# A change to a kernel

A Trainium2 kernel in Tile. Each change is traced through the code before it is run; then its result is given, and at the end why.

## The inputs

From the reference program:

~~~python
D_MODEL = 1024
BATCH = 1
SEQ = 256
DEPTH = 1
CONV_DIM = 512
CONV_GROUPS = 8
CONV_K = 3
HGRN_HEADS = 4
HGRN_DK = 128
HGRN_DV = 128
HGRN_FDIM = HGRN_HEADS * HGRN_DK
HGRN_VDIM = HGRN_HEADS * HGRN_DV
CHUNK = 32
N_BRANCH = 2
IN_COL_SIZES = (CONV_DIM, CONV_DIM, CONV_DIM,
                HGRN_FDIM, HGRN_FDIM, HGRN_FDIM, HGRN_VDIM, HGRN_VDIM,
                D_MODEL, D_MODEL)
IN_COLS = 3 * CONV_DIM + 3 * HGRN_FDIM + 2 * HGRN_VDIM + N_BRANCH * D_MODEL
N_EXPERTS = 32
TOP_K = 4
D_FF = D_MODEL
SWIGLU_ALPHA = 1.702
SWIGLU_LIMIT = 7.0
MOE_BLOCK = 256
DN_ALPHA = (2.0 * DEPTH) ** 0.25
DN_BETA = (8.0 * DEPTH) ** -0.25
LN_EPS = 1e-5
RMS_EPS = 1e-6
kernel_name = "hybrid_conv_hgrn2_moe_deepnorm_encoder"
_drawn_inputs = setup_inputs
def setup_inputs(seed: int = 0) -> dict:
    key = jax.random.key(seed)
    ks = jax.random.split(key, 20)
    f32 = jnp.float32
    def nrm(k, shape, s):
        return jax.random.normal(k, shape, f32) * s
    return {
        "x": nrm(ks[0], (BATCH, SEQ, D_MODEL), 1.0),
        "w_in": nrm(ks[1], (DEPTH, D_MODEL, IN_COLS), D_MODEL ** -0.5),
        "conv_w": nrm(ks[2], (DEPTH, CONV_K, CONV_DIM), CONV_K ** -0.5),
        "p_a": nrm(ks[3], (DEPTH, CONV_DIM, D_MODEL), CONV_DIM ** -0.5),
        "hgrn_lb_logits": nrm(ks[4], (2, DEPTH + 1, HGRN_FDIM), 0.3),
        "hgrn_norm_w": 1.0 + nrm(ks[5], (DEPTH, HGRN_VDIM), 0.02),
        "p_b": nrm(ks[6], (DEPTH, HGRN_VDIM, D_MODEL), HGRN_VDIM ** -0.5),
        "w_o": nrm(ks[7], (DEPTH, D_MODEL, D_MODEL), D_MODEL ** -0.5 * DN_BETA),
        "ln1_g": 1.0 + nrm(ks[8], (DEPTH, D_MODEL), 0.02),
        "ln1_b": nrm(ks[9], (DEPTH, D_MODEL), 0.02),
        "w_router": nrm(ks[10], (DEPTH, D_MODEL, N_EXPERTS), D_MODEL ** -0.5),
        "b_router": nrm(ks[11], (DEPTH, N_EXPERTS), 0.01),
        "w1": nrm(ks[12], (DEPTH, N_EXPERTS, D_MODEL, 2 * D_FF), D_MODEL ** -0.5),
        "b1": nrm(ks[13], (DEPTH, N_EXPERTS, 2 * D_FF), 0.01),
        "w2": nrm(ks[14], (DEPTH, N_EXPERTS, D_FF, D_MODEL), D_FF ** -0.5 * DN_BETA),
        "b2": nrm(ks[15], (DEPTH, N_EXPERTS, D_MODEL), 0.01),
        "ln2_g": 1.0 + nrm(ks[16], (DEPTH, D_MODEL), 0.02),
        "ln2_b": nrm(ks[17], (DEPTH, D_MODEL), 0.02),
    }
def setup_inputs(seed=0):
    import zlib
    import numpy as np
    out = dict(_drawn_inputs(seed))
    spreads = {}
    factors = {'hgrn_lb_logits': 5.659,
     'hgrn_norm_w': 8.0,
     'b_router': 3.28,
     'b1': 8.0,
     'b2': 8.0,
     'ln2_g': 2.857,
     'ln2_b': 2.874}
    for name, (base, spread) in spreads.items():
        noise = np.random.default_rng([zlib.crc32(name.encode()), seed]).standard_normal(out[name].shape)
        drawn = base * np.exp(spread * noise) if base else spread * noise
        out[name] = __import__('jax').numpy.asarray(drawn.astype(out[name].dtype))
    for name, factor in factors.items():
        out[name] = (out[name] * factor).astype(out[name].dtype)
    return out
~~~

## The kernel

This version passes the check below. Parts that the changes do not touch are left out, as marked.

~~~python
from contextlib import ExitStack
import concourse.bass as bass
import concourse.tile as tile
from concourse import mybir
from concourse._compat import with_exitstack
from concourse.bass import ds
from concourse.masks import make_identity
F32 = mybir.dt.float32
BF16 = mybir.dt.bfloat16
I32 = mybir.dt.int32
U32 = mybir.dt.uint32
F32R = mybir.dt.float32r
AF = mybir.ActivationFunctionType
OP = mybir.AluOpType
AX = mybir.AxisListType
P = 128
T = 256
NT = T // P
DM = 1024
NK = DM // P
NH = 4
CH = 32
NCH = T // CH
NE = 32
TOPK = 4
DFF = 1024
CAP = 64
OFF = 1024.0
NA, NB, NC_, ND = 4, 9, 4, 4
DN_ALPHA = 2.0 ** 0.25
LIMIT = 7.0
SW_ALPHA = 1.702
LN_EPS = 1e-5
RMS_EPS = 1e-6
@with_exitstack
def encoder(ctx: ExitStack, tc: tile.TileContext, x, w_in, conv_w, p_a, lbl, norm_w, p_b, w_o, ln1_g, ln1_b,
# ... lines 37 to 40 left out
    w_r, w1, b1, w2, b2 = w_r[0], w1[0], b1[0], w2[0], b2[0]
    out = out[0]
    mm = nc.tensor.matmul
    H2 = 2 * P
    const = ctx.enter_context(tc.tile_pool(name="const", bufs=1))
    psum = ctx.enter_context(tc.tile_pool(name="psum", bufs=4, space=bass.MemoryType.PSUM))
    chunks_a = ctx.enter_context(tc.tile_pool(name="chunks_a", bufs=NA, side="right"))
    mix_ctx = ExitStack()
    m1 = mix_ctx.enter_context(tc.tile_pool(name="operands", bufs=1))
    sp = mix_ctx.enter_context(tc.tile_pool(name="split", bufs=3))
    m2_ctx = ExitStack()
    mp = m2_ctx.enter_context(tc.tile_pool(name="mixer", bufs=1))
    rt = ctx.enter_context(tc.tile_pool(name="routing", bufs=1, side="right"))
    chunks_b = ctx.enter_context(tc.tile_pool(name="chunks_b", bufs=NB, side="right"))
    chunks_c = ctx.enter_context(tc.tile_pool(name="chunks_c", bufs=NC_, side="right"))
    def bank(tag, name):
        return psum.tile([P, 512], F32, name=name, tag=tag, bufs={"a": 3, "b": 5}[tag])
    def rows_chunk(src, k, pool=chunks_a, cuts=1):
        ck = pool.tile([P, 2048], F32, name="ck")
        if k == 1:
            nc.sync.dma_start(ck, src)
            return ck
        v, src = ck.rearrange("p (k f) -> p k f", k=k), src.rearrange("(k p) f -> p k f", p=P)
        for i in range(cuts):
            ks = slice(i * k // cuts, (i + 1) * k // cuts)
            nc.sync.dma_start(v[:, ks], src[:, ks])
        return v
    xs = const.tile([P, NT, DM], F32, name="xs")
    nc.sync.dma_start(xs[:, 0, :], x[0:P, :])
    nc.sync.dma_start(xs[:, 1, :], x[P:T, :])
    xh = m1.tile([P, NK, T], F32R, name="xh", tag="xh")
    xl = m1.tile([P, NK, T], F32R, name="xl", tag="xl")
    yah = m1.tile([P, 4, T], F32R, name="yah", tag="yah")
    yal = m1.tile([P, 4, T], F32R, name="yal", tag="yal")
    ybh = m1.tile([P, 4, T], F32R, name="ybh", tag="ybh")
    ybl = m1.tile([P, 4, T], F32R, name="ybl", tag="ybl")
    NR = 64
    rows = mp.tile([NR, P], F32, name="rows")
    def load_rows():
        nc.sync.dma_start(rows[0:16, :], lbl.rearrange("a l (h d) -> (a l h) d", d=P))
        nc.sync.dma_start(rows[16:28, :], conv_w.rearrange("k (j d) -> (k j) d", d=P))
        nc.sync.dma_start(rows[28:32, :], norm_w.rearrange("a (h d) -> (a h) d", d=P))
        nc.sync.dma_start(rows[32:40, :], ln1_g.rearrange("a (k d) -> (a k) d", d=P))
        nc.sync.dma_start(rows[40:48, :], ln1_b.rearrange("a (k d) -> (a k) d", d=P))
        nc.sync.dma_start(rows[48:56, :], ln2_g.rearrange("a (k d) -> (a k) d", d=P))
        nc.sync.dma_start(rows[56:64, :], ln2_b.rearrange("a (k d) -> (a k) d", d=P))
    ident = const.tile([P, P], F32, name="ident")
    make_identity(nc, ident)
    mhalf = const.tile([P, 2], F32, name="mhalf")
    nc.vector.memset(mhalf, -0.5)
    seg = mp.tile([P, 2 * T], F32, name="seg")
    nc.vector.memset(seg, 1.0)
    nc.vector.memset(seg.rearrange("p (c t) -> p c t", t=CH)[:, :, 0:1], 0.0)
    smask_f = mp.tile([P, 2, NT, CH], F32, name="smask_f")
# ... lines 95 to 101 left out
    smask = mp.tile([P, 2, NT, CH], U32, name="smask")
    nc.vector.tensor_copy(smask, smask_f)
    tri = const.tile([P, P], BF16, name="tri")
# ... lines 105 to 109 left out
    ones_sq = const.tile([P, P], BF16, name="ones_sq")
    nc.vector.memset(ones_sq, 1.0)
    iota_e = const.tile([P, NE], F32, name="iota_e")
    nc.gpsimd.iota(iota_e, pattern=[[1, NE]], base=0, channel_multiplier=0, allow_small_or_imprecise_dtypes=True)
    iota_s = const.tile([P, CAP], F32, name="iota_s")
    nc.gpsimd.iota(iota_s, pattern=[[1, CAP]], base=-int(OFF), channel_multiplier=0,
                   allow_small_or_imprecise_dtypes=True)
    ones_row = const.tile([1, P], F32, name="ones_row")
    nc.vector.memset(ones_row, 1.0)
    stack = const.tile([P, NE], F32, name="stack")
# ... lines 120 to 122 left out
    sel = const.tile([96, NE], BF16, name="sel")
    nc.vector.tensor_copy(sel, stack[0:96, :])
    cols = const.tile([P, NR], F32, name="cols")
# ... lines 126 to 128 left out
    g1c, b1c, g2c, b2c = cols[:, 32:40], cols[:, 40:48], cols[:, 48:56], cols[:, 56:64]
    lb = mp.tile([P, 2, NH], F32, name="lb")
    oml = mp.tile([P, 2, NH], F32, name="oml")
    noml = mp.tile([P, 2, NH], F32, name="noml")
    def constants():
# ... lines 134 to 137 left out
        lmax = mp.tile([P, 2, NH], F32, name="lmax")
        nc.vector.tensor_max(lmax, lg4[:, :, 0], lg4[:, :, 1])
        lex = mp.tile([P, 2, 2, NH], F32, name="lex")
# ... lines 141 to 144 left out
        lsum = mp.tile([P, 2, NH], F32, name="lsum")
# ... lines 146 to 151 left out
    def mm3(dst, pairs, start, stop):
        todo = [(st[a], mv[b]) for a, b in ((0, 0), (0, 1), (1, 0)) for st, mv in pairs]
        for i, (st, mv) in enumerate(todo):
            mm(dst, st, mv, start=start and i == 0, stop=stop and i == len(todo) - 1, skip_group_check=True)
    def two_parts(hi, lo, src):
        nc.scalar.copy(hi, src)
        nc.vector.tensor_tensor(lo, src, hi, op=OP.subtract)
    assert (NB, NC_) == (9, 4)
    hold_c = [chunks_c.tile([P, 2048], F32, name="ck") for _ in range(NC_)]
# ... lines 161 to 166 left out
    hold = [chunks_b.tile([P, 2048], F32, name="ck") for _ in range(NB)]
# ... lines 168 to 170 left out
    kt = lf
# ... lines 172 to 175 left out
    gs = mp.tile([P, 2, 2, NCH], F32, name="gs")
    gr = mp.tile([P, 2, 2, NCH], F32, name="gr")
    vs = rt.tile([P, 2, NT, 2, P], F32, name="v", tag="xg")
    cfs = rt.tile([P, 2, 2, NT, CH], F32, name="cf", tag="oneh", bufs=2)
    ybs = [rt.tile([P, NT, P], F32, name="yb", tag=t, bufs=n) for t, n in (("oneh", 2), ("oh", 1))]
# ... lines 181 to 183 left out
    op_, held = [], []
    steps, loads, loaded = [], [], []
    later, tasks, parts, last_use = [], [], {}, {}
    def add_load(load):
        loads.append(load)
        return len(loads) - 1
    def add_step(ck, view, shape, products, after=None, tiles=None):
        last_use[ck] = len(steps)
        steps.append((ck, view, shape, products, after, tiles))
    def load_on(n):
        while len(loaded) < len(loads) and (len(loaded) < NA or last_use[len(loaded) - NA] < n):
            loaded.append(loads[len(loaded)]())
    def split(n):
        ck, view, shape, _, _, tiles = steps[n]
        src = view(loaded[ck])
        if tiles:
            hi, lo = tiles()
        else:
            hi = sp.tile([P] + shape, F32R, name="hi")
            lo = sp.tile([P] + shape, F32R, name="lo")
        nc.scalar.copy(hi, src)
        nc.vector.tensor_tensor(lo, src, hi, op=OP.subtract)
        parts[n] = (hi, lo)
    ahead, PF = [], [8, 10, 26, 29, 34, 37, 39, 40, 42, 43, 47, 53, 58, 58]
    pools = {"a": chunks_a, "b": chunks_b, "c": chunks_c}
    ring = "b" * NB + "c" * NC_ + "a" * NA + "d" * ND
    turn = [0]
    def slot():
        turn[0] += 1
        return pools[ring[(turn[0] - 1) % len(ring)]]
    def load_w1_part(e, k):
        return rows_chunk(w1[e, k * P:(k + 1) * P, :], 1, slot())
    def load_w2_part(e, q):
        return rows_chunk(w2[e, 2 * q * P:(2 * q + 2) * P, :], 2, slot())
    def load_ahead():
        e, j = divmod(len(ahead), NK + 4)
        ahead.append(load_w1_part(e, j) if j < NK else load_w2_part(e, j - NK))
    def run(first, last):
        for n in range(first, last):
# ... lines 223 to 232 left out
            for i in range(2):
# ... lines 234 to 236 left out
                for t in list(tasks):
                    if n + i / 2 >= t[0] and (2 * n + i) % t[2] == 0 and next(t[1], "end") == "end":
                        tasks.remove(t)
    def project(c0, after, natural=False):
        state = {}
        def half(h):
            def products(w, i):
                if h == 0 and i == 0:
                    state["ps"] = bank("a", "pj").rearrange("p (i f) -> p i f", i=2)
                pv = state["ps"]
                s = slice(i * P, (i + 1) * P)
                if natural:
                    pairs = [((xh[:, k, s], xl[:, k, s]), (w[0][:, k - 4 * h, :], w[1][:, k - 4 * h, :]))
                             for k in range(4 * h, 4 * h + 4)]
                else:
                    pairs = [((w[0][:, k - 4 * h, s], w[1][:, k - 4 * h, s]), (xh[:, k, :], xl[:, k, :]))
                             for k in range(4 * h, 4 * h + 4)]
                mm3(pv[:, i, :], pairs, h == 0 and i == 0, h == 1)
            return products
        ck = add_load(lambda: rows_chunk(w_in[:, c0:c0 + H2], NK, cuts=2 if c0 == 1536 else 1))
# ... lines 257 to 259 left out
    def got_q(p):
        def f(ps):
            hs = slice(2 * p, 2 * p + 2)
            nc.scalar.activation(qT[:, hs, :], ps, AF.Sigmoid)
            later.append(lambda: nc.vector.tensor_mul(qT[:, hs, :], qT[:, hs, :], ps))
        return f
    def got_f(p, d):
        def f(ps):
            nc.scalar.activation(sig[p][:, d], ps, AF.Sigmoid)
        return f
    def got_i(p):
        def f(ps):
            nc.scalar.copy(vs[:, p], ps.rearrange("p n (h e) -> p n h e", h=2))
        return f
# ... lines 274 to 300 left out
        at = lambda i: [dec[:, d].rearrange("p (h c t) -> p h c t", h=2, t=CH)[:, :, :, i if d == 0 else CH - 1 - i]
                        for d in range(2)]
# ... lines 303 to 313 left out
        nc.scalar.activation(flat(kt), flat(xx), AF.Exp, scale=-1.0)
# ... lines 315 to 323 left out
    def head(h):
        p, h2 = h // 2, h % 2
        v, qp, dg, kn, S, yb = vs[:, p], xxs[p], dgs[:, h2], kns[:, h2], Ss[h2], ybs[h2]
# ... lines 327 to 347 left out
        for tt in range(NT):
# ... lines 349 to 368 left out
        for tt in range(NT):
# ... lines 370 to 377 left out
        ss = mp.tile([P, NT], F32, name="ss", bufs=2)
        for tt in range(NT):
# ... lines 380 to 382 left out
        rs = mp.tile([P, NT], F32, name="rs", bufs=2)
        nc.gpsimd.tensor_tensor(rs, ss, mhalf[:, 0:NT], op=OP.pow)
        yield
        for tt in range(NT):
# ... lines 387 to 389 left out
        for tt in range(NT):
# ... lines 391 to 396 left out
    def got_c(p):
        def f(ps):
            nc.scalar.copy(cc, ps)
            nc.gpsimd.memset(z[:, :, 0:1], 0.0)
            nc.gpsimd.memset(z[:, :, T + 1:T + 2], 0.0)
        return f
    def got_h(p):
        def f(ps):
            nc.vector.tensor_mul(z[:, :, 1:T + 1], cc, ps)
            def conv():
                for i in range(2):
                    j = 2 * p + i
                    nc.scalar.activation(cc[:, i], z[:, i, 0:T], AF.Copy, scale=taps[:, 0, j:j + 1])
                    for n in (1, 2):
                        nc.vector.scalar_tensor_tensor(cc[:, i], z[:, i, n:n + T], taps[:, n, j:j + 1], cc[:, i],
                                                       op0=OP.mult, op1=OP.add)
            later.append(conv)
        return f
    def got_b(p):
        def f(ps):
            nc.vector.tensor_mul(cc, cc, ps)
            later.append(lambda: two_parts(yah[:, 2 * p:2 * p + 2, :], yal[:, 2 * p:2 * p + 2, :], cc))
        return f
    def got_g(p):
        def f(ps):
            hs = slice(2 * p, 2 * p + 2)
            nc.scalar.activation(gwT[:, hs, :], ps, AF.Sigmoid)
            def silu():
                for i in range(2):
                    h = 2 * p + i
                    nc.vector.scalar_tensor_tensor(gwT[:, h, :], gwT[:, h, :], nw[:, h:h + 1], ps[:, i, :],
                                                   op0=OP.mult, op1=OP.mult)
            later.append(silu)
        return f
    def got_gate(q, i):
        return lambda ps: nc.scalar.activation(sg[q][:, i], ps, AF.Sigmoid)
    wr = const.tile([P, NK, NE], F32, name="wr")
    br_col = mp.tile([NE, 1], F32, name="br_col")
    bsp = const.tile([96, 2 * DM], BF16, name="bsp")
    rrow = const.tile([P, 2, NE], F32, name="rrow")
    def load_small():
        nc.sync.dma_start(wr, w_r.rearrange("(k p) e -> p k e", p=P))
        nc.sync.dma_start(br_col, b_r.rearrange("a e -> e a"))
        yield
    def biases():
        def load(src):
            bf = half_of(8, len(bfs) % 2)[0:96]
            for r in range(3):
                nc.sync.dma_start(bf[r * NE:(r + 1) * NE, :], src)
            return bf
# ... lines 447 to 459 left out
    def router_constants():
# ... lines 461 to 467 left out
        rcol = mp.tile([P, 2], F32, name="rcol")
# ... lines 469 to 482 left out
        def products(wp, jj):
            if jj == 0:
                state["ps"] = bank("a", "ab").rearrange("p (i t) -> p i t", i=2)
            s = slice(jj * P, (jj + 1) * P)
            mm3(state["ps"][:, jj, :], [((wp[0][:, k, s], wp[1][:, k, s]), (yh[:, k, :], yl[:, k, :]))
                                        for k in range(4)], jj == 0, True)
        def after():
            nc.vector.tensor_mul(sg[q][:, i], sg[q][:, i], state["ps"])
            if i:
                nc.vector.tensor_tensor(sg[q][:, 0], sg[q][:, 0], sg[q][:, 1], op=OP.add)
                two_parts(mxh[:, 2 * q:2 * q + 2, :], mxl[:, 2 * q:2 * q + 2, :], sg[q][:, 0])
        add_step(branch_ck[i], lambda ck: ck[:, :, (q % 2) * H2:(q % 2 + 1) * H2], [4, H2], products, after)
    branch_ck = {}
    def out_step(k):
        if k % 2 == 0:
            branch_ck["o"] = add_load(lambda: rows_chunk(w_o[k * P:(k + 2) * P, :], 2))
        def products(w, tt):
            if k >= 4:
                if tt:
                    held.append((k, w))
                return
            if k == 0 and tt == 0:
                op_.extend([bank("b", f"op{n}{i}") for i in range(2)] for n in range(NT))
            for i in range(2):
                c, s = slice(i * 512, (i + 1) * 512), slice(tt * P, (tt + 1) * P)
                mm3(op_[tt][i], [((mxh[:, k, s], mxl[:, k, s]), (w[0][:, c], w[1][:, c]))], k == 0, False)
        tiles = None
        if k >= 6:
            tags = ("yah", "yal") if k == 6 else ("ybh", "ybl")
            tiles = lambda: [m1.tile([P, 1024], F32R, name=f"wo{k}{i}", tag=t) for i, t in enumerate(tags)]
# ... lines 513 to 539 left out
    ENG = {mybir.EngineType.SP, mybir.EngineType.PE, mybir.EngineType.Activation, mybir.EngineType.DVE,
           mybir.EngineType.Pool}
    with tc.manual_schedule(engines=ENG):
# ... lines 543 to 546 left out
        for tt in range(NT):
# ... lines 548 to 555 left out
        mxh = m1.tile([P, NK, T], F32R, name="mxh", tag="xh")
        mxl = m1.tile([P, NK, T], F32R, name="mxl", tag="xl")
# ... lines 558 to 560 left out
    run(n_br + 4, n_br + NK)
    def wo_part(tt, i, part):
        c, s = slice(i * 512, (i + 1) * 512), slice(tt * P, (tt + 1) * P)
        for k, w in part:
            mm3(op_[tt][i], [((mxh[:, k, s], mxl[:, k, s]), (w[0][:, c], w[1][:, c]))], False, k == NK - 1)
    def moe_tile(n):
        shape, dt, bufs = {"g": ([P, 512], F32, 1), "s": ([P, 512], F32, 1), "a": ([P, 512], F32, 1),
                           "aT": ([P, 4, P], F32, 1), "gT": ([P, 2, NT, P], F32, 1),
                           "ys0": ([P, 512], F32, 1), "ys1": ([P, 512], F32, 1),
                           "gated": ([P, NT, 3, CAP], F32, 1), "xg": ([P, NK, 2 * CAP], F32, 1),
                           "oneh": ([P, NT, 2, CAP], F32, 2)}[n]
        return (rt if n in ("xg", "oneh") else ep).tile(shape, dt, name=n, tag=n, bufs=bufs)
    def swiglu(gl, ln):
        g, s, a = moe_tile("g"), moe_tile("s"), moe_tile("a")
        nc.vector.tensor_scalar(g, gl, LIMIT, None, op0=OP.min)
        nc.scalar.activation(s, g, AF.Sigmoid, scale=SW_ALPHA)
        nc.vector.tensor_tensor(g, g, s, op=OP.mult)
        nc.vector.tensor_scalar(a, ln, LIMIT, -LIMIT, op0=OP.min, op1=OP.max)
        nc.vector.scalar_tensor_tensor(a, a, 1.0, g, op0=OP.add, op1=OP.mult)
        return a
    def bias_mm(dst, e, lo, n=512, start=True, **kw):
        mm(dst, sel[:, e:e + 1].to_broadcast([96, CAP]), bsp[:, lo:lo + n], start=start, stop=False, **kw)
    def first_layer(e, xg, c1, aT=None):
        e2 = e % 2
        hb = [bank("a", f"hb{i}") for i in range(2)]
        for i in range(2):
            for ct in range(2):
                bias_mm(hb[i][ct * 64:(ct + 1) * 64, :], e, i * DFF + ct * 512)
        yield
        for k, i in [(k, i) for k in range(NK - 2) for i in range(2)] + [(k, i) for i in range(2) for k in (6, 7)]:
            if (k, i) == (2, 0):
                yield
            for ct in range(2):
                lo = i * DFF + ct * 512
                mm(hb[i][ct * 64:(ct + 1) * 64, :], xg[:, k, e2 * CAP:(e2 + 1) * CAP], c1[k][:, lo:lo + 512],
                   start=False, stop=k == NK - 1)
        a = swiglu(hb[0], hb[1])
        yield
        tp = bank("a", "atp")
        for j in range(4):
            nc.tensor.transpose(tp[:, j * P:(j + 1) * P], a[:, j * P:(j + 1) * P], ident)
        if aT is None:
            aT = moe_tile("aT")
        nc.scalar.copy(aT, tp.rearrange("p (j s) -> p j s", j=4))
        yield aT
    def norm_factors(stats, tag):
        nf = rt.tile([P, 4], F32, name=f"nf{tag}")
        mu, var, ve, rs = (nf[:, i:i + 1] for i in range(4))
        nc.vector.bn_aggr(nf[:, 0:2], stats)
        nc.vector.tensor_scalar(ve, var, LN_EPS, None, op0=OP.add)
        nc.gpsimd.tensor_tensor(rs, ve, mhalf[:, 0:1], op=OP.pow)
        return mu, rs
    zn = xs
    msk = rt.tile([P, NT, NE], BF16, name="msk")
    mx = rt.tile([P, NT, 8], F32, name="mx")
    oh = rt.tile([P, NT * TOPK, NE], F32, name="oh", tag="oh")
    pos = const.tile([P, NT, NE], F32, name="pos")
    oneh0 = moe_tile("oneh")
    g0 = [None, None]
    def gather0(tt, ks=range(NK)):
        for k in ks:
            if tt == 0 and k % 4 == 0:
                g0[k // 4] = bank("b", f"g0{k}")
            mm(g0[k // 4][:, k % 4 * P:(k % 4 + 1) * P], zn[:, tt, k * P:(k + 1) * P],
               oneh0[:, tt].rearrange("p e s -> p (e s)"), start=tt == 0 and k % 4 == 0, stop=tt == 1,
               skip_group_check=True)
    def route(tt):
        hT = rt.tile([P, NK, P], F32, name="hT", tag="xg")
        st = rt.tile([P, 2, 6], F32, name=f"st1{tt}")
        for i in range(2):
            s = slice(i * 512, (i + 1) * 512)
            nc.vector.scalar_tensor_tensor(zn[:, tt, s], xs[:, tt, s], DN_ALPHA, op_[tt][i], op0=OP.mult, op1=OP.add)
            nc.vector.bn_stats(st[:, i, :], zn[:, tt, s])
            if i:
                mu, rs = norm_factors(st, f"1{tt}")
                nm = rt.tile([P, 2], F32, name=f"nm{tt}")
                nc.vector.tensor_scalar(nm[:, 0:1], mu, -1.0, None, op0=OP.mult)
            yield
            tp = bank("a", "htp")
            for k4 in range(4):
                k = i * 4 + k4
                nc.tensor.transpose(tp[:, k4 * P:(k4 + 1) * P], zn[:, tt, k * P:(k + 1) * P], ident)
            nc.scalar.copy(hT[:, i * 4:i * 4 + 4, :], tp.rearrange("p (k t) -> p k t", k=4))
            if i == 0:
                yield
        yield
        rp = bank("a", "rp")
        for k in range(NK):
            g = k % 4
            mm(rp[g * NE:(g + 1) * NE, 0:P], wr[:, k, :], hT[:, k, :], start=k < 4, stop=k >= 4)
        r4 = rt.tile([P, P], F32, name="r4")
        nc.vector.tensor_copy(r4, rp[:, 0:P])
        nc.vector.tensor_scalar(nm[:, 1:2], nm[:, 0:1], rs, None, op0=OP.mult)
        yield
        lp = bank("a", "lp")[:, 0:NE]
        mm(lp, r4, stack, start=True, stop=True)
        lg = rt.tile([P, NE], F32, name="lg")
        nc.vector.scalar_tensor_tensor(lg, rrow[:, 1, :], nm[:, 0:1], lp, op0=OP.mult, op1=OP.add)
        nc.vector.scalar_tensor_tensor(lg, lg, rs, rrow[:, 0, :], op0=OP.mult, op1=OP.add)
        for i in range(2):
            s = slice(i * 512, (i + 1) * 512)
            nc.scalar.activation(zn[:, tt, s], zn[:, tt, s], AF.Identity, bias=nm[:, 1:2], scale=rs)
        ix = rt.tile([P, 8], U32, name="ix")
        nc.vector.max(mx[:, tt, :], lg)
        nc.vector.max_index(ix, mx[:, tt, :], lg)
        ixf = rt.tile([P, TOPK], F32, name="ixf")
        nc.vector.tensor_copy(ixf, ix[:, 0:TOPK])
        oht = oh[:, tt * TOPK:(tt + 1) * TOPK, :]
        nc.vector.tensor_tensor(oht, iota_e[:, None, :].to_broadcast([P, TOPK, NE]),
                                ixf[:, :, None].to_broadcast([P, TOPK, NE]), op=OP.is_equal)
        with nc.allow_low_precision("zeros and ones"):
            nc.vector.tensor_reduce(msk[:, tt, :], oht.rearrange("p k e -> p e k"), axis=AX.X, op=OP.add)
        yield
        pp = bank("a", "pp")[:, 0:NE]
        if tt:
            mm(pp, ones_sq, msk[:, 0, :], start=True, stop=False)
        mm(pp, tri, msk[:, tt, :], start=tt == 0, stop=True)
        nc.vector.tensor_copy(pos[:, tt, :], pp)
        nc.vector.tensor_tensor(oneh0[:, tt], iota_s[:, None, :].to_broadcast([P, 2, CAP]),
                                pos[:, tt, 0:2, None].to_broadcast([P, 2, CAP]), op=OP.is_equal)
        yield
    with tc.manual_schedule(engines={mybir.EngineType.PE, mybir.EngineType.DVE}):
        r0, r1 = route(0), route(1)
        wo_part(0, 0, held)
# ... lines 685 to 712 left out
    def gathered(gp, xg, kk):
        for k4 in range(4):
            k = 4 * kk + k4
            src = gp[:, k4 * P:(k4 + 1) * P]
            if kk:
                nc.scalar.activation(xg[:, k, :], src, AF.Identity, bias=b1c[:, k:k + 1], scale=g1c[:, k:k + 1])
            else:
                nc.vector.tensor_scalar(xg[:, k, :], src, g1c[:, k:k + 1], b1c[:, k:k + 1], op0=OP.mult, op1=OP.add)
    mix_ctx.close()
    ep = ctx.enter_context(tc.tile_pool(name="experts", bufs=1, reuse_waits="tile"))
    pools["d"] = ctx.enter_context(tc.tile_pool(name="chunks_d", bufs=ND, side="right", reuse_waits="tile"))
    acc = ep.tile([P, NT, DM], F32, name="acc")
# ... lines 725 to 727 left out
    gt = const.tile([P, NT, NE], F32, name="gt")
    gov = const.tile([P, NT, NE], F32, name="gov")
    over_i = const.tile([1, 1], I32, name="over_i")
    def gates():
        e4 = rt.tile([P, NT, TOPK], F32, name="e4")
        nc.vector.tensor_tensor(e4, mx[:, :, 0:TOPK], mx[:, :, 0:1].to_broadcast([P, NT, TOPK]), op=OP.subtract)
        nc.scalar.activation(e4, e4, AF.Exp)
        s4 = rt.tile([P, NT], F32, name="s4")
        nc.vector.tensor_reduce(s4, e4, axis=AX.X, op=OP.add)
        nc.vector.reciprocal(s4, s4)
        nc.vector.tensor_tensor(e4, e4, s4[:, :, None].to_broadcast([P, NT, TOPK]), op=OP.mult)
        nc.vector.tensor_tensor(oh, oh, e4.rearrange("p n k -> p (n k)")[:, :, None].to_broadcast([P, NT * TOPK, NE]),
                                op=OP.mult)
        nc.vector.tensor_reduce(gt, oh.rearrange("p (n k) e -> p n e k", n=NT), axis=AX.X, op=OP.add)
        nc.vector.scalar_tensor_tensor(gov, pos, float(CAP) - OFF, gt, op0=OP.is_ge, op1=OP.mult)
        cnt = bank("a", "cnt")
        for tt in range(NT):
            mm(cnt[0:1, 0:NE], ones_sq[:, 0:1], msk[:, tt, :], start=tt == 0, stop=tt == NT - 1)
        over = rt.tile([1, 2], F32, name="over")
        nc.vector.tensor_reduce(over[:, 0:1], cnt[0:1, 0:NE], axis=AX.X, op=OP.max)
        nc.vector.tensor_scalar(over[:, 1:2], over[:, 0:1], float(CAP), None, op0=OP.is_gt)
        nc.vector.tensor_copy(over_i, over[:, 1:2])
    def load_w1(e):
        return [load_w1_part(e, k) if i >= n_ahead else ahead[i] for k, i in ((k, e * 12 + k) for k in range(NK))]
    def load_w2(e):
        return [load_w2_part(e, q) if i >= n_ahead else ahead[i] for q, i in ((q, e * 12 + NK + q) for q in range(4))]
    n_ahead = len(ahead)
    def row_b(cols_, half):
        ps = bank("b", "row_b")
        for k4 in range(4):
            k = half * 4 + k4
            mm(ps[:, k4 * P:(k4 + 1) * P], cols_[:, k:k + 1].to_broadcast([P, P]), ident, start=True, stop=True)
        return ps
    def places(g):
        es = slice(2 * g, 2 * g + 2)
        oneh = moe_tile("oneh")
        nc.vector.tensor_tensor(oneh, iota_s[:, None, None, :].to_broadcast([P, NT, 2, CAP]),
                                pos[:, :, es, None].to_broadcast([P, NT, 2, CAP]), op=OP.is_equal)
        return oneh
    def gather(oneh):
        xg = moe_tile("xg")
        for kk in range(2):
            gp = bank("a", "gthp")
            for k4 in range(4):
                k = 4 * kk + k4
                for tt in range(NT):
                    mm(gp[:, k4 * P:(k4 + 1) * P], zn[:, tt, k * P:(k + 1) * P],
                       oneh[:, tt].rearrange("p e s -> p (e s)"), start=tt == 0, stop=tt == NT - 1)
            gathered(gp, xg, kk)
        return xg
    def weighted(g, oneh):
        es = slice(2 * g, 2 * g + 2)
        gated = moe_tile("gated")
        nc.vector.tensor_tensor(gated[:, :, 0:2], oneh, gt[:, :, es, None].to_broadcast([P, NT, 2, CAP]), op=OP.mult)
        nc.vector.tensor_copy(gated[:, :, 2], gated[:, :, 0])
        return gated
    def scatter_weights(gated):
        tp = bank("b", "gtp").rearrange("p (o n t) -> p o n t", o=2, n=NT)
        for tt in range(NT):
            for o in range(2):
                nc.tensor.transpose(tp[:, o, tt, :], gated[:, tt, o:o + 2].rearrange("p e s -> p (e s)"), ident)
        gT = moe_tile("gT")
        nc.scalar.copy(gT, tp)
        return gT
    def second_layer(e, y, aT, c2, kts=range(NK)):
        for kt in kts:
            hh, j = kt // 4, kt % 4
            for half in range(2):
                ct = half ^ (e % 2)
                mm(y[half][ct * 64:(ct + 1) * 64, :], aT[:, j, hh * 64:(hh + 1) * 64],
                   c2[kt // 2][:, kt % 2, half * 512:(half + 1) * 512], start=kt == 0, stop=kt == NK - 1)
    def outputs(y):
        ys = [moe_tile("ys0"), moe_tile("ys1")]
        for half in range(2):
            nc.scalar.copy(ys[half], y[half])
        return ys
    def combine(g, ys, gT, part):
        for tt, half in [(tt, half) for tt in range(NT) for half in range(2)][part]:
            cb = bank("b", "cb")
            mm(cb, gT[:, half, tt, :], ys[half], start=True, stop=True)
            s = slice(half * 512, (half + 1) * 512)
            if g == 0:
                nc.vector.tensor_copy(acc[:, tt, s], cb)
            else:
                nc.vector.tensor_add(acc[:, tt, s], acc[:, tt, s], cb)
    b2r = ep.tile([NE, DM], F32, name="b2r")
    nc.scalar.dma_start(b2r, b2)
    gmT = ep.tile([NE, T], F32, name="gmT")
    def gates_across():
        gm = rt.tile([P, NT, NE], F32, name="gm", tag="r4")
        nc.vector.tensor_sub(gm, gt, gov)
        tp = bank("b", "gmtp")
        for tt in range(NT):
            nc.tensor.transpose(tp[0:NE, tt * P:(tt + 1) * P], gm[:, tt, :], ident)
        nc.vector.tensor_copy(gmT, tp[0:NE, 0:T])
    def residual(i):
        s = slice(i * 512, (i + 1) * 512)
        g_b, b_b = row_b(g1c, i), row_b(b1c, i)
        for tt in range(NT):
            t = moe_tile("sa"[tt])
            nc.vector.tensor_tensor(t, zn[:, tt, s], g_b, op=OP.mult)
            nc.vector.tensor_tensor(t, t, b_b, op=OP.add)
            nc.vector.scalar_tensor_tensor(acc[:, tt, s], t, DN_ALPHA, acc[:, tt, s], op0=OP.mult, op1=OP.add)
        for tt in range(NT):
            bb = bank("b", "bb")
            mm(bb, gmT[:, tt * P:(tt + 1) * P], b2r[:, s], start=True, stop=True)
            nc.vector.tensor_add(acc[:, tt, s], acc[:, tt, s], bb)
    LAST = NE // 2 - 1
    before = None
    with tc.manual_schedule(engines=ENG):
        for g in range(LAST):
            oneh, xg = nxt
            y = [bank("b", f"y{i}") for i in range(2)] if g == 0 else None
            for e in (2 * g, 2 * g + 1):
                c1, c2 = load_w1(e), load_w2(e)
                if e % 2:
                    gated, oneh1 = weighted(g, oneh), places(g + 1)
                f = first_layer(e, xg, c1) if e else f0
                for _ in range(3 if e else 2):
                    next(f)
                if e % 2:
                    nxt = oneh1, gather(oneh1)
                elif e:
                    combine(*before, slice(0, 3))
                else:
                    gates()
                aT = next(f)
                if e % 2:
                    gT = scatter_weights(gated)
                elif e:
                    combine(*before, slice(3, 4))
                    y = [bank("b", f"y{i}") for i in range(2)]
                second_layer(e, y, aT, c2)
                if e == 0:
                    gates_across()
                if e in (8, 10):
                    residual(e // 2 - 4)
            before = g, outputs(y), gT
    ea, eb_ = NE - 2, NE - 1
    oneh, xg = nxt
    c1a, c1b, c2a = load_w1(ea), load_w1(eb_), load_w2(ea)
    CW = (128,) * 4
    c2b = []
    src = w2[eb_].rearrange("(k p) (h f) -> p k h f", p=P, h=2)
    lo = 0
    for cw in CW:
        nk = 2048 // (2 * cw)
        views = []
        for k0 in range(0, NK, nk):
            assert ring[turn[0] % len(ring)] != "a"
            ck = slot().tile([P, 2048], F32, name="ck").rearrange("p (k h f) -> p k h f", k=nk, h=2)
            for k in range(0, nk, 4):
                for half in range(2):
                    nc.sync.dma_start(ck[:, k:k + 4, half, :], src[:, k0 + k:k0 + k + 4, half, lo:lo + cw])
            views += [ck[:, k] for k in range(nk)]
        c2b.append(views)
        lo += cw
    assert "a" not in [ring[(turn[0] + i) % len(ring)] for i in range(2)]
    gb2, ys = (slot().tile([P, 2048], F32, name="ck").rearrange("p (i f) -> p i f", i=2) for _ in range(2))
    ya, aTa = [bank("b", "ya")] * 2, ys[:, 0, 512:1024].rearrange("p (j s) -> p j s", j=4)
    pieces = [slice(sum(CW[:c]), sum(CW[:c + 1])) for c in range(len(CW))]
    fa, fb = first_layer(ea, xg, c1a, aTa), first_layer(eb_, xg, c1b)
    with tc.manual_schedule(engines=ENG):
        gated = weighted(LAST, oneh)
        for _ in range(3):
            next(fa)
        combine(*before, slice(0, 4))
        gT = scatter_weights(gated)
        for j, cols_ in enumerate((g2c, b2c)):
            for i in range(2):
                nc.scalar.copy(gb2[:, j, i * 512:(i + 1) * 512], row_b(cols_, i))
        next(fb)
        next(fb)
        next(fa)
        next(fb)
        second_layer(ea, ya, aTa, c2a, range(4))
        aTb = next(fb)
        second_layer(ea, ya, aTa, c2a, range(4, NK))
        for half in range(2):
            h = slice(half * 64, (half + 1) * 64)
            nc.scalar.copy(ys[h, half, 0:512], ya[half][h, :])
    more = nc.values_load(over_i[0:1, 0:1], min_val=0, max_val=1)
    with tc.If(more > 0):
        with tc.For_i(0, NE, 1) as e:
            gcol = ep.tile([P, NT, 1], F32, name="gcol")
            nc.vector.tensor_copy(gcol, gov[:, :, ds(e, 1)])
            def bias(src, lo, dst):
                r = ep.tile([1, 512], F32, name="br", tag="g")
                nc.sync.dma_start(r, src[ds(e, 1), lo:lo + 512])
                mm(dst, ones_row, r, start=True, stop=False)
            for tt in range(NT):
                hT2 = rt.tile([P, NK, P], F32, name="hT2", tag="xg")
                for kk in range(2):
                    tp = bank("a", "rhtp")
                    for k4 in range(4):
                        k = kk * 4 + k4
                        nc.tensor.transpose(tp[:, k4 * P:(k4 + 1) * P], zn[:, tt, k * P:(k + 1) * P], ident)
                    gathered(tp, hT2, kk)
                hb = [bank("b", f"rb{i}") for i in range(4)]
                for i in range(4):
                    bias(b1, i * 512, hb[i])
                for k in range(NK):
                    ck = rows_chunk(w1[ds(e, 1), k * P:(k + 1) * P, :].rearrange("a p f -> (a p) f"), 1)
                    for i in range(4):
                        mm(hb[i], hT2[:, k, :], ck[:, i * 512:(i + 1) * 512], start=False, stop=k == NK - 1)
                aT2 = rt.tile([P, NK, P], F32, name="aT2", tag="xg")
                for ct in range(2):
                    a = swiglu(hb[ct], hb[2 + ct])
                    tp = bank("a", "ratp")
                    for j in range(4):
                        nc.tensor.transpose(tp[:, j * P:(j + 1) * P], a[:, j * P:(j + 1) * P], ident)
                    nc.scalar.copy(aT2[:, ct * 4:ct * 4 + 4, :], tp.rearrange("p (j s) -> p j s", j=4))
                yb = [bank("a", f"ryb{i}") for i in range(2)]
                for i in range(2):
                    bias(b2, i * 512, yb[i])
                for q in range(4):
                    ck = rows_chunk(w2[ds(e, 1), 2 * q * P:(2 * q + 2) * P, :].rearrange("a p f -> (a p) f"), 2)
                    for k2 in range(2):
                        for i in range(2):
                            mm(yb[i], aT2[:, 2 * q + k2, :], ck[:, k2, i * 512:(i + 1) * 512], start=False,
                               stop=q == 3 and k2 == 1)
                for i in range(2):
                    s = slice(i * 512, (i + 1) * 512)
                    nc.vector.scalar_tensor_tensor(acc[:, tt, s], yb[i], gcol[:, tt, :], acc[:, tt, s], op0=OP.mult,
                                                   op1=OP.add)
    st2 = [ep.tile([P, 8, 6], F32, name=f"st2{tt}") for tt in range(NT)]
    def last_layer(c, kts):
        cs = pieces[c]
        for half in range(2):
            h = slice((1 - half) * 64, (2 - half) * 64)
            if kts[0] == 0:
                yb[c].append(bank("b", "yb")[:, 0:CW[c]])
        for kt in kts:
            for half in range(2):
                h = slice((1 - half) * 64, (2 - half) * 64)
                mm(yb[c][half][h, :], aTb[:, kt % 4, kt // 4 * 64:(kt // 4 + 1) * 64], c2b[c][kt][:, half, :],
                   start=kt == 0, stop=kt == NK - 1)
    def last_rows(c):
        nc.scalar.copy(ys[64:P, 0, pieces[c]], yb[c][0][64:P, :])
        nc.vector.tensor_copy(ys[0:64, 1, pieces[c]], yb[c][1][0:64, :])
    def last_combine(c):
        cs, final = pieces[c], c == len(CW) - 1
        for tt in range(NT):
            if not final:
                cb = bank("a", "cbc").rearrange("p (h f) -> p h f", h=2)[:, :, 0:CW[c]]
            else:
                cb = cbs[tt]
            for half in range(2):
                mm(cb[:, half, :], gT[:, half, tt, :], ys[:, half, cs], start=half == 0 and not final, stop=True,
                   skip_group_check=True)
            av = halves[tt][:, :, cs]
            if not final:
                nc.vector.tensor_add(av, av, cb)
            for half in range(2):
                for b in range(0, CW[c], P):
                    nc.vector.bn_stats(st2[tt][:, half * 4 + (cs.start + b) // P, :],
                                       (cb if final else av)[:, half, b:b + P])
            if final:
                nc.scalar.copy(av, cb)
    def last_sum():
        for tt in range(NT):
            cb = bank("a", "cbc").rearrange("p (h f) -> p h f", h=2)[:, :, 0:CW[-1]]
            for half in range(2):
                mm(cb[:, half, :], ident, halves[tt][:, half, pieces[-1]], start=half == 0, stop=False,
                   skip_group_check=True)
            cbs.append(cb)
    yb, cbs = [[] for _ in CW], []
    halves = [acc[:, tt, :].rearrange("p (h f) -> p h f", h=2) for tt in range(NT)]
    def first_pass(tt, s):
        nc.vector.scalar_tensor_tensor(o[tt][:, s], o[tt][:, s], nf[:, 0, tt:tt + 1], gb2[:, 0, s], op0=OP.subtract,
                                       op1=OP.mult)
    def second_pass(tt, s):
        nc.vector.scalar_tensor_tensor(o[tt][:, s], o[tt][:, s], nf[:, 3, tt:tt + 1], gb2[:, 1, s], op0=OP.mult,
                                       op1=OP.add)
        nc.sync.dma_start(out[tt * P:(tt + 1) * P, s], o[tt][:, s])
    with tc.manual_schedule(engines=ENG):
        last_layer(0, range(NK))
        for c in range(1, len(CW) + 1):
            last_rows(c - 1)
            if c < len(CW):
                last_layer(c, range(4))
            last_combine(c - 1)
            if c < len(CW):
                last_layer(c, range(4, NK))
            if c == len(CW) - 2:
                last_sum()
        o = [acc[:, tt, :] for tt in range(NT)]
        nf = ep.tile([P, 4, NT], F32, name="nf2")
        for tt in range(NT):
            nc.vector.bn_aggr(nf[:, 0:2, tt], st2[tt])
        nc.vector.tensor_scalar(nf[:, 2, :], nf[:, 1, :], LN_EPS, None, op0=OP.add)
        nc.gpsimd.tensor_tensor(nf[:, 3, :], nf[:, 2, :], mhalf, op=OP.pow)
        SP_ = 576
        work = [(0, slice(0, 512)), (0, slice(512, 1024)), (1, slice(0, SP_))]
        first_pass(*work[0])
        nc.vector.tensor_scalar(nf[:, 2, 1:2], nf[:, 0, 1:2], nf[:, 3, 1:2], -1.0, op0=OP.mult, op1=OP.mult)
        s, n = slice(SP_, 1024), o[1][:, SP_:]
        nc.scalar.activation(n, n, AF.Identity, bias=nf[:, 2, 1:2], scale=nf[:, 3, 1:2])
        nc.gpsimd.tensor_tensor(n, n, gb2[:, 0, s], op=OP.mult)
        nc.gpsimd.tensor_tensor(n, n, gb2[:, 1, s], op=OP.add)
        nc.scalar.dma_start(out[P:T, s], n)
        for i, w in enumerate(work):
            if i < 2:
                first_pass(*work[i + 1])
            second_pass(*w)
_INS = ["x", "w_in", "conv_w", "p_a", "hgrn_lb_logits", "hgrn_norm_w", "p_b", "w_o", "ln1_g", "ln1_b",
        "w_router", "b_router", "w1", "b1", "w2", "b2", "ln2_g", "ln2_b"]
_OUTS = [((1, 256, 1024), "float32")]
def kernel(**inputs):
    import numpy as _np
    import concourse.bacc as _bacc
    import concourse.tile as _tile
    from concourse import mybir as _mybir
    from concourse.bass_utils import run_bass_kernel_spmd as _run
    nc = _bacc.Bacc("TRN2", target_bir_lowering=False, num_devices=1, dynamic_dma_scratch_size=1024)
    arrays, args = {}, []
    for name in _INS:
        a = _np.ascontiguousarray(inputs[name])
        arrays[f"in_{name}_dram"] = a
        args.append(nc.dram_tensor(f"in_{name}_dram", a.shape, _mybir.dt.from_np(a.dtype), kind="ExternalInput").ap())
    for i, (shape, dtype) in enumerate(_OUTS):
        dt = _mybir.dt.from_np(_np.dtype(dtype))
        args.append(nc.dram_tensor(f"out_{i}_dram", shape, dt, kind="ExternalOutput").ap())
    with _tile.TileContext(nc) as tc:
        encoder(tc, *args)
    r = _run(nc, [arrays], core_ids=[0])
    got = tuple(r.results[0][f"out_{i}_dram"] for i in range(len(_OUTS)))
    return got[0]
~~~

## The check

Each version is built for the chip and then run in the instruction-level simulator with its race detector on. The run must end, and the outputs must be finite and agree with the reference within bounds. A version can fail by a data race, a semaphore race, a deadlock, NaN or inf, wrong values, a read of memory that it has not written, or a refusal by the build. The simulator fills memory that was never written with NaN and refuses most reads of bytes that still belong to an earlier tile. Tile gives a tile its slot at its first write; tiles of one tag take their slots in the order in which the code first writes them, while other ready work may be reordered; a deadlock over slots is found when the kernel is built.

## Change 1, to the kernel above

~~~diff
--- before.py
+++ after.py
@@ -862,51 +862,35 @@
                     gates_across()
                 if e in (8, 10):
                     residual(e // 2 - 4)
+                if e == 12:
+                    more = nc.values_load(over_i[0:1, 0:1], min_val=0, max_val=1)
             before = g, outputs(y), gT
     ea, eb_ = NE - 2, NE - 1
     oneh, xg = nxt
-    c1a, c1b, c2a = load_w1(ea), load_w1(eb_), load_w2(ea)
-    CW = (128,) * 4
+    c1a = load_w1(ea)
+    gb2, ys = (slot().tile([P, 2048], F32, name="ck").rearrange("p (i f) -> p i f", i=2) for _ in range(2))
+    c1b, c2a = load_w1(eb_), load_w2(ea)
+    assert "a" not in [ring[(turn[0] + i) % len(ring)] for i in range(-4, 4)]
     c2b = []
-    src = w2[eb_].rearrange("(k p) (h f) -> p k h f", p=P, h=2)
-    lo = 0
-    for cw in CW:
-        nk = 2048 // (2 * cw)
-        views = []
-        for k0 in range(0, NK, nk):
-            assert ring[turn[0] % len(ring)] != "a"
-            ck = slot().tile([P, 2048], F32, name="ck").rearrange("p (k h f) -> p k h f", k=nk, h=2)
-            for k in range(0, nk, 4):
-                for half in range(2):
-                    nc.sync.dma_start(ck[:, k:k + 4, half, :], src[:, k0 + k:k0 + k + 4, half, lo:lo + cw])
-            views += [ck[:, k] for k in range(nk)]
-        c2b.append(views)
-        lo += cw
-    assert "a" not in [ring[(turn[0] + i) % len(ring)] for i in range(2)]
-    gb2, ys = (slot().tile([P, 2048], F32, name="ck").rearrange("p (i f) -> p i f", i=2) for _ in range(2))
+    for q in range(4):
+        c2b.append(rows_chunk(w2[eb_, 2 * q * P:(2 * q + 2) * P, :], 2, slot(), cuts=2 if q == 3 else 1))
     ya, aTa = [bank("b", "ya")] * 2, ys[:, 0, 512:1024].rearrange("p (j s) -> p j s", j=4)
-    pieces = [slice(sum(CW[:c]), sum(CW[:c + 1])) for c in range(len(CW))]
     fa, fb = first_layer(ea, xg, c1a, aTa), first_layer(eb_, xg, c1b)
     with tc.manual_schedule(engines=ENG):
+        for j, cols_ in enumerate((g2c, b2c)):
+            for i in range(2):
+                nc.scalar.copy(gb2[:, j, i * 512:(i + 1) * 512], row_b(cols_, i))
         gated = weighted(LAST, oneh)
         for _ in range(3):
             next(fa)
         combine(*before, slice(0, 4))
         gT = scatter_weights(gated)
-        for j, cols_ in enumerate((g2c, b2c)):
-            for i in range(2):
-                nc.scalar.copy(gb2[:, j, i * 512:(i + 1) * 512], row_b(cols_, i))
         next(fb)
         next(fb)
         next(fa)
         next(fb)
-        second_layer(ea, ya, aTa, c2a, range(4))
+        second_layer(ea, ya, aTa, c2a, range(2))
         aTb = next(fb)
-        second_layer(ea, ya, aTa, c2a, range(4, NK))
-        for half in range(2):
-            h = slice(half * 64, (half + 1) * 64)
-            nc.scalar.copy(ys[h, half, 0:512], ya[half][h, :])
-    more = nc.values_load(over_i[0:1, 0:1], min_val=0, max_val=1)
     with tc.If(more > 0):
         with tc.For_i(0, NE, 1) as e:
             gcol = ep.tile([P, NT, 1], F32, name="gcol")
@@ -950,86 +934,61 @@
                     s = slice(i * 512, (i + 1) * 512)
                     nc.vector.scalar_tensor_tensor(acc[:, tt, s], yb[i], gcol[:, tt, :], acc[:, tt, s], op0=OP.mult,
                                                    op1=OP.add)
-    st2 = [ep.tile([P, 8, 6], F32, name=f"st2{tt}") for tt in range(NT)]
-    def last_layer(c, kts):
-        cs = pieces[c]
+    yb = [bank("a", "yb") for _ in range(2)]
+    st2 = [ep.tile([P, 2, 6], F32, name=f"st2{tt}") for tt in range(NT)]
+    nf = [ep.tile([P, 4], F32, name=f"nf2{tt}") for tt in range(NT)]
+    cbs = []
+    rows_of = lambda odd, half: slice((half ^ odd) * 64, ((half ^ odd) + 1) * 64)
+    def sum_so_far(tt):
+        cbs.append([bank("b", "cb") for _ in range(2)])
         for half in range(2):
-            h = slice((1 - half) * 64, (2 - half) * 64)
-            if kts[0] == 0:
-                yb[c].append(bank("b", "yb")[:, 0:CW[c]])
-        for kt in kts:
+            mm(cbs[tt][half], ident, acc[:, tt, half * 512:(half + 1) * 512], start=True, stop=False,
+               skip_group_check=True)
+    def join(tt, odd, cs=slice(0, 512)):
+        for half in range(2):
+            h = rows_of(odd, half)
+            mm(cbs[tt][half][:, cs], gT[h, half, tt, :], ys[h, half, cs], start=False, stop=odd == 1,
+               skip_group_check=True)
+    def first_pass(tt, half):
+        s = slice(half * 512, (half + 1) * 512)
+        nc.vector.scalar_tensor_tensor(acc[:, tt, s], cbs[tt][half], nf[tt][:, 0:1], gb2[:, 0, s], op0=OP.subtract,
+                                       op1=OP.mult)
+    def second_pass(tt, half):
+        s = slice(half * 512, (half + 1) * 512)
+        nc.vector.scalar_tensor_tensor(acc[:, tt, s], acc[:, tt, s], nf[tt][:, 3:4], gb2[:, 1, s], op0=OP.mult,
+                                       op1=OP.add)
+        (nc.sync if half else nc.scalar).dma_start(out[tt * P:(tt + 1) * P, s], acc[:, tt, s])
+    with tc.manual_schedule(engines=ENG):
+        second_layer(ea, ya, aTa, c2a, range(2, 4))
+        sum_so_far(0)
+        second_layer(ea, ya, aTa, c2a, range(4, NK))
+        sum_so_far(1)
+        for half in range(2):
+            h = rows_of(0, half)
+            nc.scalar.copy(ys[h, half, 0:512], ya[half][h, :])
+        second_layer(eb_, yb, aTb, c2b, range(2))
+        join(0, 0)
+        second_layer(eb_, yb, aTb, c2b, range(2, 4))
+        join(1, 0)
+        second_layer(eb_, yb, aTb, c2b, range(4, NK))
+        for i in range(2):
+            cs = slice(i * 256, (i + 1) * 256)
+            nc.scalar.copy(ys[rows_of(1, 0), 0, cs], yb[0][rows_of(1, 0), cs])
+            nc.vector.tensor_copy(ys[rows_of(1, 1), 1, cs], yb[1][rows_of(1, 1), cs])
+        for tt in range(NT):
+            for i in range(2):
+                join(tt, 1, slice(i * 256, (i + 1) * 256))
+        for tt in range(NT):
             for half in range(2):
-                h = slice((1 - half) * 64, (2 - half) * 64)
-                mm(yb[c][half][h, :], aTb[:, kt % 4, kt // 4 * 64:(kt // 4 + 1) * 64], c2b[c][kt][:, half, :],
-                   start=kt == 0, stop=kt == NK - 1)
-    def last_rows(c):
-        nc.scalar.copy(ys[64:P, 0, pieces[c]], yb[c][0][64:P, :])
-        nc.vector.tensor_copy(ys[0:64, 1, pieces[c]], yb[c][1][0:64, :])
-    def last_combine(c):
-        cs, final = pieces[c], c == len(CW) - 1
-        for tt in range(NT):
-            if not final:
-                cb = bank("a", "cbc").rearrange("p (h f) -> p h f", h=2)[:, :, 0:CW[c]]
-            else:
-                cb = cbs[tt]
+                nc.vector.bn_stats(st2[tt][:, half, :], cbs[tt][half])
+            nc.vector.bn_aggr(nf[tt][:, 0:2], st2[tt])
+            nc.vector.tensor_scalar(nf[tt][:, 2:3], nf[tt][:, 1:2], LN_EPS, None, op0=OP.add)
+            nc.gpsimd.tensor_tensor(nf[tt][:, 3:4], nf[tt][:, 2:3], mhalf[:, 0:1], op=OP.pow)
+        for tt in range(NT):
             for half in range(2):
-                mm(cb[:, half, :], gT[:, half, tt, :], ys[:, half, cs], start=half == 0 and not final, stop=True,
-                   skip_group_check=True)
-            av = halves[tt][:, :, cs]
-            if not final:
-                nc.vector.tensor_add(av, av, cb)
+                first_pass(tt, half)
             for half in range(2):
-                for b in range(0, CW[c], P):
-                    nc.vector.bn_stats(st2[tt][:, half * 4 + (cs.start + b) // P, :],
-                                       (cb if final else av)[:, half, b:b + P])
-            if final:
-                nc.scalar.copy(av, cb)
-    def last_sum():
-        for tt in range(NT):
-            cb = bank("a", "cbc").rearrange("p (h f) -> p h f", h=2)[:, :, 0:CW[-1]]
-            for half in range(2):
-                mm(cb[:, half, :], ident, halves[tt][:, half, pieces[-1]], start=half == 0, stop=False,
-                   skip_group_check=True)
-            cbs.append(cb)
-    yb, cbs = [[] for _ in CW], []
-    halves = [acc[:, tt, :].rearrange("p (h f) -> p h f", h=2) for tt in range(NT)]
-    def first_pass(tt, s):
-        nc.vector.scalar_tensor_tensor(o[tt][:, s], o[tt][:, s], nf[:, 0, tt:tt + 1], gb2[:, 0, s], op0=OP.subtract,
-                                       op1=OP.mult)
-    def second_pass(tt, s):
-        nc.vector.scalar_tensor_tensor(o[tt][:, s], o[tt][:, s], nf[:, 3, tt:tt + 1], gb2[:, 1, s], op0=OP.mult,
-                                       op1=OP.add)
-        nc.sync.dma_start(out[tt * P:(tt + 1) * P, s], o[tt][:, s])
-    with tc.manual_schedule(engines=ENG):
-        last_layer(0, range(NK))
-        for c in range(1, len(CW) + 1):
-            last_rows(c - 1)
-            if c < len(CW):
-                last_layer(c, range(4))
-            last_combine(c - 1)
-            if c < len(CW):
-                last_layer(c, range(4, NK))
-            if c == len(CW) - 2:
-                last_sum()
-        o = [acc[:, tt, :] for tt in range(NT)]
-        nf = ep.tile([P, 4, NT], F32, name="nf2")
-        for tt in range(NT):
-            nc.vector.bn_aggr(nf[:, 0:2, tt], st2[tt])
-        nc.vector.tensor_scalar(nf[:, 2, :], nf[:, 1, :], LN_EPS, None, op0=OP.add)
-        nc.gpsimd.tensor_tensor(nf[:, 3, :], nf[:, 2, :], mhalf, op=OP.pow)
-        SP_ = 576
-        work = [(0, slice(0, 512)), (0, slice(512, 1024)), (1, slice(0, SP_))]
-        first_pass(*work[0])
-        nc.vector.tensor_scalar(nf[:, 2, 1:2], nf[:, 0, 1:2], nf[:, 3, 1:2], -1.0, op0=OP.mult, op1=OP.mult)
-        s, n = slice(SP_, 1024), o[1][:, SP_:]
-        nc.scalar.activation(n, n, AF.Identity, bias=nf[:, 2, 1:2], scale=nf[:, 3, 1:2])
-        nc.gpsimd.tensor_tensor(n, n, gb2[:, 0, s], op=OP.mult)
-        nc.gpsimd.tensor_tensor(n, n, gb2[:, 1, s], op=OP.add)
-        nc.scalar.dma_start(out[P:T, s], n)
-        for i, w in enumerate(work):
-            if i < 2:
-                first_pass(*work[i + 1])
-            second_pass(*w)
+                second_pass(tt, half)
 _INS = ["x", "w_in", "conv_w", "p_a", "hgrn_lb_logits", "hgrn_norm_w", "p_b", "w_o", "ln1_g", "ln1_b",
         "w_router", "b_router", "w1", "b1", "w2", "b2", "ln2_g", "ln2_b"]
 _OUTS = [((1, 256, 1024), "float32")]
~~~

### Trace

1. The hunks in order:
 - `more = nc.values_load(over_i...)` moves into the expert loop at `e == 12`, inside `manual_schedule(engines=ENG)`.
 - Ring slots: `gb2, ys` are taken between `c1a` and `c1b`. `c2b` becomes four `rows_chunk` tiles, the last with two cuts. The assert is new.
 - The `row_b` to `gb2` copies move ahead of `weighted`. Before the `If`, `second_layer(ea...)` runs only kt 0-1, so `ya` stays open across it.
 - After the `If`: `yb` is two "a" banks and `cbs` four "b" banks. `st2` is [P,2,6] and `nf` two [P,4] tiles. `sum_so_far`, `join`, the passes and the output DMAs are rewritten.

2. Ring arithmetic. The length is 9+4+4+4 = 21. Experts 0 to 29 take 360 slots, and 360 mod 21 = 3. `c1a` takes positions 3-10 (six b, two c). `gb2, ys` take 11 and 12, both c. `c1b` takes 13-20 (four a, four d). `c2a` takes 0-3 and `c2b` 4-7, all b. At the assert turn is 382, mod 21 = 4, so it examines positions 0-7, all b, and holds.

3. Can a slot wait close a cycle? `gb2` (index 368) follows index 347, expert 28's w2 q=3. `ys` (369) follows 348, expert 29's w1 k=0. Both are read before the tail. `c1b`'s a slots follow expert 29's w1 k=1..4. `c2a` q=3 (381) follows 360, `c1a` k=0. `c2b` (382-385) follows `c1a` k=1..4. Those `c1a` chunks are read by `fa`, which needs nothing from `c2a` or `c2b`. In pool c, the `c1a` k=6,7 DMAs are written before `gb2`, and `ys` is first written by `fa`'s copy into `aTa`. No cycle forms.

4. Does the fallback overwrite anything now live across the `If`? Its `rows_chunk` calls use `chunks_a`, whose last tiles are `c1b` k=0..3. `aTb = next(fb)` comes after their last product. `gb2` and `ys` (with `aTa`) sit in c; `c2a` and `c2b` in b. `aTb` is tag "aT" and `gT` is "gT"; the fallback writes "g", "s", "a", "xg" and `gcol`. None of these collide, and `xg` has been consumed by both generators.

5. "b" banks, five. The leading `row_b` tiles are each copied out by ScalarE. `outputs(y)` reads the loop's `y` before that, and the combine banks and `gtp` drain too. Across the `If`, `ya` holds one and `rb0..rb3` four: exactly 5, with `ya` first written before them. Afterwards `ya` plus `sum_so_far(0)` is 3, and `sum_so_far(1)` makes 5 while `ya` is open. No further "b" bank is requested. "a" has three: `hb` and `atp` are finished before the `If`, and `yb` takes two.

6. `values_load`: who writes `over_i`? `gates()` does, at e = 0, through `nc.vector.tensor_copy(over_i, over[:, 1:2])`; the load is traced at e = 12. `gates` depends only on `mx`, `oh`, `pos`, `msk` and the constant `ones_sq`, so no engine waits on something behind its own load. e = 12 is reached (g = 6) and the Python name is bound before `tc.If(more > 0)`. Nothing rewrites `over_i` after that.

7. Generators. `first_layer` yields four times. `fa` gets three nexts plus one, `fb` two, one and one, as before. `fb`'s `swiglu` reuses the single-buffer "a" after `next(fa)` has emitted `fa`'s transposes.

8. Indices. `c2b[q]` is [P,2,1024] from rows 2qP to (2q+2)P, matching `c2[kt // 2][:, kt % 2, ...]`. For ea = 30, ct = half: `ya` rows 0-63 and 64-127 of one bank. Each start=True clears only its own quadrants, as the Trainium skill's PSUM page states, so the halves do not clear each other. For eb_ = 31, ct = half^1: `yb[0][64:128]` and `yb[1][0:64]`, and `rows_of(1, half)` gives those rows.

9. `gT` rows. Transpose o=0 puts (even, odd) on partitions 0-63 and 64-127; o=1 puts (odd, even), since `gated[:, :, 2]` copies 0. `join(tt, 0)` half 1 uses rows 64-127, the even expert, where `ya[1][64:128]` went. `join(tt, 1)` half 0 uses 64-127 and half 1 uses 0-63, both odd. Every `ys` element read was written: even rows by the `ya` copies, odd rows by the two 256-column pieces. `aTa` sits in columns 512-1023, clear of them.

10. Accumulation. `mm(cbs[tt][half], ident, acc...)` with start=True covers 128 partitions by 512 columns, setting every bit; both joins have start=False and so add. Combine, residual and fallback additions to `acc` precede `sum_so_far`, so the total is complete. Both column halves are joined for odd.

11. Is there a row-tile conflict? The PSUM page warns that two TensorE writes from different row tiles into one bank may collide, and Tile does not cover that. Bank `cbs[0][0]` gets rows 0-63 in `join(0,0)` and 64-127 in `join(0,1)`. Between them lie `second_layer` matmuls with K = 128, which use all row groups. The same holds for `cbs[1]`, with range(4, NK) between. Inside one `join`, half 0 and half 1 go to different banks. In the final loop each bank sees only one row tile: 64-127 for half 0, 0-63 for half 1. Since `join(tt, 1)` waits for the copies of `yb` into `ys`, which wait for `second_layer` matmuls behind both `join(tt, 0)` calls, and matmuls start and end in program order, overlapping writes of different row tiles to one bank do not occur.

12. Final norm. `bn_stats` reads 512 PSUM columns, as in `route`; `bn_aggr` takes [P,2,6]. `first_pass` has one PSUM input, `cbs`, and SBUF `gb2`, which is legal. GpSimd touches only `nf` and `mhalf`, in SBUF. The algebra is (z - mean)*g, then *rstd + b. `acc` is overwritten after the PE read, a tracked hazard, and each DMA follows its `second_pass`. All four (tt, half) blocks are stored.

13. Cross-engine bank access: ScalarE reads `yb[0]` while VectorE reads `yb[1]`, separate banks. `bn_stats` on `cbs[0]` may overlap joins into `cbs[1]`, also separate. The statistics tiles shrink, so space does not grow.

14. No fault emerges. The riskiest new access is the pair of row-tile writes into `cbs[tt][half]`, closed by TensorE's wait for the copies of `yb` into `ys`, which follow the `second_layer(eb_, yb, aTb, c2b, ...)` matmuls between them. Next is the exact 5-bank fit, closed by `ya` being the only open "b" bank at the `If`. The remaining doubt is how the builder treats `values_load` under manual scheduling, on which the Trainium skill does not say. The forecast is a pass.

Verdict before the run: it passes the check (chance of passing: 80 in 100).

### Result

The version deadlocked.

~~~text
DeadlockException: Deadlock detected!
Tile rb0_6664 (needed by I-6630, BassTileConditionalBlock from kernel.py::894) is waiting for a slot of tag 'b' of pool 'psum' (bufs=5); only 1 of that tag's slots is held (by ya_6471), but this control-flow block can't start until as many are free as its body uses.
If the tiles on a line above must be live at the same time, raise bufs= for their tag or give some of them another tag.
  line 1010, in kernel: with _tile.TileContext(nc) as tc:
~~~

## Trying a fix

The message says that `rb0`, in the block at line 894, waits for tag "b" with only `ya` holding one of five slots. Four are free, so the body needs five. Its line `hb = [bank("b", f"rb{i}") for i in range(4)]` stands inside `for tt in range(NT)`: two passes make eight tiles, enough to use all five slots. Step 5 counted one pass. The change set it off by running `second_layer(ea, ya, aTa, c2a, range(2))` before `tc.If` and the rest after it, so `ya` cannot drain first. Tags "a" and `chunks_a` are drained by then. The body must use at most four "b" slots. Making `hb` once per expert supplies that and keeps `ya` open as intended; closing `ya` before the block would undo that part.

~~~diff
--- before.py
+++ after.py
@@ -900,4 +900,5 @@
                 nc.sync.dma_start(r, src[ds(e, 1), lo:lo + 512])
                 mm(dst, ones_row, r, start=True, stop=False)
+            hb = [bank("b", f"rb{i}") for i in range(4)]
             for tt in range(NT):
                 hT2 = rt.tile([P, NK, P], F32, name="hT2", tag="xg")
@@ -908,5 +909,4 @@
                         nc.tensor.transpose(tp[:, k4 * P:(k4 + 1) * P], zn[:, tt, k * P:(k + 1) * P], ident)
                     gathered(tp, hT2, kk)
-                hb = [bank("b", f"rb{i}") for i in range(4)]
                 for i in range(4):
                     bias(b1, i * 512, hb[i])
~~~

Four "b" tiles in the body plus `ya` make exactly five. The second `tt` starts each bank anew with `bias(..., start=True)`, and Tile makes that write wait for `swiglu`'s reads of the first. After the block, `ya` and the four `cbs` banks again make five. The risk left is a fault the deadlock hid, chiefly in the 64-row `join` products or the register loaded under manual scheduling. Chance of passing: 77 in 100.

The patched version passed the check.

The pass confirms that the build's deadlock is gone and that this run's outputs agree; the patched version was not run on a chip. The patch cures the fault for the check and keeps the whole change. It gives up a separate set of `hb` tiles for the second `tt`. Whether this input takes the fallback is not shown, and neither hunk was tested alone. Draining `ya` before the `If` is another place to mend.

## Why change 1 failed

The message gives the rule that decides the case: a control-flow block starts only when as many slots of a tag are free as its body uses. Before the change, all `ya` products and both copies out of `ya` stood ahead of `tc.If`. Its bank could therefore be released first, and that protected a fallback whose body asks for more "b" tiles than the tag has slots.

On a chip. The build stops while the instructions are being ordered, so no program exists and nothing reaches a chip.

The trace in hindsight. Step 5 went wrong: "Across the `If`, `ya` holds one and `rb0..rb3` four: exactly 5". It counted one pass of the unrolled Python loop. It also did not test when the block may start: an `If` is scheduled as a discrete unit, so nothing scheduled after it can release `ya` for the body, and here the copies out of `ya` need products written behind `sum_so_far(0)`, which reads the `acc` that the body writes.

The diff showed this before the run. It moved the only drain of `ya` from before the `If` to after it, while the fallback's own loop stayed as it was.

Step 14 repeated the error when it called the exact 5-bank fit closed by "`ya` being the only open "b" bank at the `If`". One open bank is harmless only if the body uses four: the patched version keeps `ya` open and passes. Step 12 has a slip that plays no part in the fault: `bn_stats` in `route` reads `zn`, which is in SBUF, so only its width of 512 columns is the same.

To carry over. When a change leaves a tile open across a Tile control-flow block such as an `If`, count every tile of that tag that the unrolled body requests, up to `bufs`, as the most slots it can use, and check that enough slots are free before the block without any release that comes after it.
